# A change to a kernel

A Trainium2 kernel in raw Bass. Each change is traced through the code before it is run; then its result is given, and at the end why.

## The inputs

From the reference program:

~~~python
D_MODEL = 1024
BATCH = 1
SEQ = 256
DEPTH = 2
N_MIXERS = 4
N_HEADS = 8
HEAD_DIM = D_MODEL // N_HEADS
ROPE_THETA = 10000.0
Q_BLOCK = 128
HG_CHUNK = 64
DA_HALF = HEAD_DIM // 2
NSA_GROUPS = 2
NSA_HPG = N_HEADS // NSA_GROUPS
CMP_BLOCK = 32
CMP_STRIDE = 16
SLC_BLOCK = 64
SLC_TOPK = 16
WINDOW = 512
NSA_Q_BLOCK = 64
D_FF = 2816
N_EXPERTS = 8
TOP_K = 2
D_FF_EXPERT = 3584
MOE_BLOCK = 128
LN_EPS = 1e-5
NEG = -1e30
FORCE = 1e9
DEEPNORM_ALPHA = (2 * DEPTH) ** 0.25
DEEPNORM_BETA = (8 * DEPTH) ** -0.25
N_A_LAYERS = DEPTH // 2
N_B_LAYERS = DEPTH - N_A_LAYERS
CONV_WIDTH = 31
N_HEADS_2 = 16
HEAD_DIM_2 = D_MODEL // N_HEADS_2
D_FF_2 = 4 * D_MODEL
D_PLE = 256
EPS = 1e-6
NEG_BIG = -1e30
_drawn_inputs = setup_inputs
def setup_inputs(seed=0):
    out = dict(first_inputs(seed))
    for name, value in second_inputs(seed + 1).items():
        if name != "x":
            out[name + "_2"] = value
    return out
def setup_inputs(seed=0):
    import zlib
    import numpy as np
    out = dict(_drawn_inputs(seed))
    spreads = {}
    factors = {'hg_lb': 8.0,
     'hg_norm_g': 8.0,
     'da_norm_g': 8.0,
     'mix_norm_2': 3.388,
     'conv_b_pw1_2': 8.0,
     'conv_b_dw_2': 4.07,
     'conv_ln_g_2': 3.149,
     'conv_ln_b_2': 8.0,
     'conv_b_pw2_2': 2.697,
     'kv_norm_2': 6.17,
     'ple_norm_2': 8.0}
    for name, (base, spread) in spreads.items():
        noise = np.random.default_rng([zlib.crc32(name.encode()), seed]).standard_normal(out[name].shape)
        drawn = base * np.exp(spread * noise) if base else spread * noise
        out[name] = __import__('jax').numpy.asarray(drawn.astype(out[name].dtype))
    for name, factor in factors.items():
        out[name] = (out[name] * factor).astype(out[name].dtype)
    return out
~~~

## The kernel

This version passes the check below. Parts that the changes do not touch are left out, as marked.

~~~python
import math
from contextlib import ExitStack
import numpy as np
import concourse.bass as bass
from concourse import mybir
P = 128
D = 1024
SEQ = 256
NB = SEQ // P
KT = D // P
NH = 8
DEPTH = 2
W = 512
HALF = W // 2
D_FF, D_FFE = 2816, 3584
# ... lines 16 to 25 left out
SPLITS = 3
# ... lines 27 to 34 left out
C_ID, C_AID, C_CAUS = 0, P, 2 * P
# ... lines 36 to 46 left out
BLOCKS = [(b, q) for b in range(NB) for q in range(2)]
BLOCK = [range(2 * b, 2 * b + 2) for b in range(NB)]
# ... lines 49 to 81 left out
class Plan:
# ... lines 83 to 87 left out
        self.halves = []
        self.told = []
        self.used = self.sums = 0
    def new_chunks(self, n, loads):
        first = self.chunk
# ... lines 93 to 97 left out
    def use(self, chunk, part, told=None):
        if told is None:
            self.used += 1
            told = "used", self.used
# ... lines 102 to 108 left out
    def use_mlp(self, chunks, down, g0):
        self.sums += NB
        for u in range(len(chunks) + 1):
# ... lines 112 to 114 left out
            if u >= 1:
                for x in down[u - 1]:
                    last = u == len(chunks) and x is down[u - 1][-1]
# ... lines 118 to 126 left out
    def take_steps(self, turned):
        g, t = self.steps, []
        for x in turned:
            t.append(self.turns if x else None)
            self.turns += bool(x)
        self.steps += len(turned)
        return g, t
# ... lines 134 to 137 left out
def _program(nc, t, ctx):
    def sb(name, shape, dt=F32):
        return ctx.enter_context(nc.sbuf_tensor(name, shape, dt))
    def sem(name):
        return ctx.enter_context(nc.semaphore(name))
    acc = ctx.enter_context(nc.psum_tensor("acc", [P, 4, W], F32))
    up = ctx.enter_context(nc.psum_tensor("up", [P, 2, W], F32))
    tp = ctx.enter_context(nc.psum_tensor("tp", [P, 2, W], F32))
# ... lines 146 to 149 left out
    xTh = sb("xTh", [P, KT, SEQ], F32R)
    xTl = sb("xTl", [P, KT, SEQ], F32R)
    big = sb("big", [P, H_END])
    rows = big[:, 0:2 * D]
    stage = sb("stage", [P, 2, W])
    half = sb("half", [P, 2, W])
# ... lines 156 to 158 left out
    hTh = sb("hTh", [P, 2, W], F32R)
    hTl = sb("hTl", [P, 2, W], F32R)
# ... lines 161 to 171 left out
    sc = sb("sc", [P, NB, 8])
# ... lines 173 to 189 left out
    ident = cst[:, C_ID:C_ID + P]
# ... lines 191 to 202 left out
    flat = lambda a: a.rearrange("p a b -> p (a b)")
# ... lines 204 to 253 left out
    row_scale = [sc[:, b, 3:4] for b in range(NB)]
# ... lines 255 to 265 left out
    pl = Plan()
# ... lines 267 to 276 left out
    FF_UNITS = D_FF // HALF
# ... lines 278 to 280 left out
    g_ff, t_ff = pl.take_steps([1] * (FF_UNITS * NB))
# ... lines 282 to 291 left out
    EU = D_FFE // W
# ... lines 293 to 298 left out
    def counter(reg, first):
        def at(per, plus):
            n = first * per + plus
# ... lines 302 to 309 left out
    g_cv, t_cv = pl.take_steps([1] * 8)
# ... lines 311 to 315 left out
    after = []
    for i in range(DEPTH):
        d = {}
        if i == 1:
            d["T_q"] = pl.take_turns(4)
            d["c_k"] = pl.new_chunks(4, one(4))
            d["g_kv"], d["t_kv"] = pl.take_steps([1] * 4 + [0] * 4)
            pl.use_project([d["c_k"] + c for c in range(4)], d["g_kv"])
            d["T_q2"] = pl.take_turns(4)
            d["c_q"] = pl.new_chunks(2, one(2))
            d["g_q"], d["t_q"] = pl.take_steps([1] * 4)
            pl.use_project([d["c_q"] + c for c in range(2)], d["g_q"])
            d["T_o"] = pl.take_turns(4)
            d["c_o"] = pl.new_chunks(2, one(2))
# ... lines 330 to 338 stand in the diff
        pl.use_project([d["c_p"], d["c_p"] + 1], d["g_p"])
        after.append(d)
    w_ready = [sem(f"w_ready{s}") for s in range(RING)]
    s_hi = sem("s_hi")
    s_lo = sem("s_lo")
    s_used = sem("s_used")
# ... lines 345 to 359 left out
        sem(n) for n in ("ple_in", "ple_weights", "ple_turned", "ple_copied", "ple_product", "ple_out", "ple_kept", "ple_rows"))
    s_qz = sem("s_qz")
    s_ncz = sem("s_ncz")
    s_up = sem("s_up")
    s_act = sem("s_act")
    s_st = sem("s_st")
    s_T = sem("s_T")
    s_Te = sem("s_Te")
    s_acc = sem("s_acc")
# ... lines 369 to 372 left out
    a_ch = sem("a_ch")
    s_lbA, s_lbD = sem("s_lbA"), sem("s_lbD")
    hg_m, hg_e, hg_ab, hg_s, hg_sm, hg_o, hg_sq, hg_og = (
        sem(n) for n in ("hg_decay", "hg_exp", "hg_scaled", "hg_scores", "hg_masked", "hg_out", "hg_square", "hg_gated"))
    at_S, at_sm, at_e, at_w, at_T, at_Te, at_O, at_sq, at_og = (
# ... lines 378 to 383 stand in the diff
    moe = {n: sem(f"moe_{n}") for n in ("picked", "gath", "xgh", "xg", "turned", "pickT", "gate", "up", "act", "st", "T", "Th", "Te",
                                      "hi", "lo", "used", "down", "yeh", "yel", "give", "added", "row", "row_f", "row_no", "fetched")}
    m_ready = [sem(f"moe_ready{r}") for r in range(RAW)]
    cv_dw, cv_n = sem("conv_done"), sem("conv_normed")
    cv_diag, cv_tap, cv_sum = sem("conv_diagonals"), sem("conv_taps"), sem("conv_sums")
    f_L, f_T, f_A, f_D, f_C, f_CT, f_ct = (
        sem(n) for n in ("f_logits", "f_turned", "f_act", "f_vec", "f_sum", "f_sumT", "f_sumT_sb"))
# ... lines 391 to 397 left out
    at_mask = sem("mask_parts")
    s_y = sem("s_y")
    s_kept = sem("rows_kept")
    s_over = sem("s_over")
    p_ch = sem("p_ch")
# ... lines 403 to 408 stand in the diff
    block = ctx.enter_context(nc.Block())
    N_HGO, N_LN0, N_LN1, N_DAO, N_LN2 = (NB * i for i in range(5))
    N_CB, N_O, N_FIN = 5 * NB, 6 * NB, 7 * NB
    H_CV, H_F, H_G, H_Q, H_FIN = 0, (1, 4), (2, 5), 3, 6
    A_HG, A_FF, A_DA = 0, NB, 2 * NB
    A_PW2 = 3 * NB
    A_F0, A_O1, A_F1 = 4 * NB, 5 * NB, 6 * NB
    @block.sync
    def _(sp):
        ld = lambda out, in_, s: sp.dma_start(out, in_).then_inc(s, 16)
        kp = lambda w: w.rearrange("(k p) n -> p k n", p=P)
        def wait_slot(c):
            if RING <= c < c_after or c >= c_after + RING:
                sp.wait_ge(s_lo, pl.last_half[c - RING] + 1)
# ... lines 423 to 433 left out
        ld(ident, t["consts"][:, C_ID:C_ID + P], s_ident)
        for i, c in enumerate(HG_CHUNKS):
# ... lines 436 to 459 left out
        sp.wait_ge(s_acc, A_FF + NB)
# ... lines 461 to 467 left out
        def load_half(at, t_, p, w, k, cols_, n, waits=True):
            x = half_no(t_, p)
            if waits:
                sp.wait_ge(moe["lo"], at(PASS, x + 1))
# ... lines 472 to 476 left out
        def load_down(at, t_, p, w, u):
            for part in (1, 0) if u == 0 else (0, 1):
                load_half(at, t_, p + part, w, u * W + part * HALF, slice(0, D), 2, waits=u > 0 or part == 1)
# ... lines 480 to 489 left out
        sp.wait_ge(s_lo, before_moe)
# ... lines 491 to 501 left out
        for i in range(4):
            if i < RING:
                sp.wait_ge(moe["lo"], counter(n_extra, NE)(PASS, RAW - 5 + 2 * i))
# ... lines 505 to 535 left out
    def _(pool):
# ... lines 537 to 637 left out
    def _(act):
# ... lines 639 to 654 left out
        def split(n=1):
            nonlocal nsplit
            for _ in range(n):
                q = nsplit
                if q == last_split:
                    return
                c, part = pl.halves[q]
                if q == 0:
                    act.wait_ge(s_first, 16)
                    f(wh[:, 0, 0:D], raw_half(0)[:, 0:D], ACT.Copy).then_inc(s_qh, 1)
                    act.wait_ge(s_second, 16)
                    f(wh[:, 0, D:2 * D], raw_half(0)[:, D:2 * D], ACT.Copy).then_inc(s_hi, 1)
                    nsplit += 1
                    continue
                else:
                    act.wait_ge(w_ready[c % RING], pl.chunk_ready[c])
                if q >= SPLITS and not before_moe <= q < before_moe + SPLITS:
                    told, count = pl.told[q - SPLITS]
                    act.wait_ge(told_by[told], count)
                f(wh[:, q % SPLITS, :], raw_half(q), ACT.Copy).then_inc(s_hi, 1)
                nsplit += 1
        def turn_hi(tt, out, in_, **kw):
            act.wait_ge(s_T, tt + 1)
            f(out, in_, ACT.Copy, **kw).then_inc(s_Th, 1)
        def to_channels(t0, gain=None, order=BLOCKS, places=range(2 * NB), hi=xTh):
            for x in places:
                b, q = order[x]
                tt = t0 + x
# ... lines 683 to 691 left out
        def step_copy(tt, dst, chunk, b, nk=4):
            copy_turn(tt, dst[:, nk * chunk:nk * chunk + nk, b * P:(b + 1) * P],
                      tp[:, tt % 2, 0:nk * P].rearrange("p (k n) -> p k n", k=nk))
        def step_copy_halves(tt, chunk, b, scale=1.0):
# ... lines 696 to 701 left out
        def step_act(g, out, in_, func, **kw):
            act.wait_ge(s_up, g + 1)
            f(out, in_, func, **kw).then_inc(s_act, 1)
            acts[0] += 1
# ... lines 706 to 737 left out
        def row_roots(stage):
            for b in range(NB):
                act.wait_ge(s_ms, NB * stage + b + 1)
                f(sc[:, b, 1:2], sc[:, b, 0:1], ACT.Sqrt).then_inc(s_rt, 1)
        def rows_from_sums(a0, blocks=range(NB)):
            for b in blocks:
                act.wait_ge(s_acc, a0 + b + 1)
                for q in range(2):
                    f(h[:, b, q * W:(q + 1) * W], acc[:, 2 * b + q, :], ACT.Copy).then_inc(s_h, 1)
# ... lines 747 to 815 left out
        def mlp(g0, ts, gate, width, down_halves, scale=None, after_turns=None, by_block=False):
            for u in range(len(ts) // NB):
                if u > 0 or not by_block:
                    split()
                for b in range(NB):
                    if u == 0 and b == 1 and by_block:
                        split()
                    step_act(g0 + NB * u + b, half[:, b, 0:width], up[:, b, 0:width], gate,
                             **({} if scale is None else {"scale": scale[b]}))
                last = u == len(ts) // NB - 1
                split()
                if u >= 1:
                    split(down_halves - last)
                for b in range(NB):
                    tt = ts[NB * u + b]
                    turn_hi(tt, hTh[:, b, 0:width], tp[:, tt % 2, 0:width])
                if last and after_turns is not None:
                    after_turns()
                if last:
                    split()
# ... lines 836 to 839 left out
        mlp(g_ff, t_ff, ACT.Silu, HALF, 1, by_block=True)
# ... lines 841 to 925 left out
        def expert(at, before, following):
            for t_ in range(1, EU + 1):
# ... lines 928 to 932 left out
                down = 4 if t_ < EU or following is not None else 0
# ... lines 934 to 977 left out
        act.wait_ge(moe["down"], final(EU, EU - 1))
# ... lines 979 to 993 left out
        def conv_sum(i):
            k = CV_PE[i]
            act.wait_ge(cv_tap, CONV * (i + 1))
            f(cT[:, k, :], acc[:, i, 0:SEQ], ACT.Identity, bias=rowcols[:, 0, k:k + 1]).then_inc(cv_sum, 1)
        def diagonals(xs):
            for x in xs:
# ... lines 1000 to 1003 left out
                f(diag[:, x % DIAGS, :], ident, ACT.Copy, scale=wdw[:, CV_PE[x // CONV], x % CONV:x % CONV + 1]).then_inc(cv_diag, 1)
        for c in range(4):
# ... lines 1006 to 1011 left out
            for b in range(NB):
# ... lines 1013 to 1015 left out
                f(half[:, b, HALF:W], half[:, b, HALF:W], ACT.Sigmoid).then_inc(s_act, 1)
# ... lines 1017 to 1026 left out
        for b in range(NB):
            for q in range(2):
                tt = T_cback + 2 * b + q
                copy_turn(tt, ctm[:, b, q * W:(q + 1) * W], tp[:, tt % 2, :])
        layer_norms()
        for b in range(NB):
            for q in range(2):
                tt = T_cn + 2 * b + q
                act.wait_ge(s_T, tt + 1)
# ... lines 1036 to 1043 left out
        for i, d in enumerate(after):
            if i == 1:
# ... lines 1046 to 1049 left out
                for c in range(4):
                    split()
                    if c == 1:
                        act.wait_ge(f_L, 1)
                        f(few[0:NH2, :], acc[0:NH2, 3, 0:SEQ], ACT.Copy).then_inc(s_few, 1)
# ... lines 1055 to 1062 left out
                    if 1 <= c <= 2:
                        for b in range(NB):
                            tt = d["t_kv"][NB * (c - 1) + b]
                            act.wait_ge(s_T, tt + 1)
# ... lines 1067 to 1069 left out
                            ins.then_inc(s_Te, 1)
                    split()
                to_channels(d["T_q2"], 1, places=BLOCK[1])
                act.wait_ge(f_CT, 1)
                f(ncT[0:NH2, :], acc[0:NH2, 1, 0:SEQ], ACT.Copy, scale=-1.0).then_inc(f_ct, 1)
                act.wait_ge(f_ct, 1)
                act.wait_ge(s_Te, d["t_kv"][3] + 1)
# ... lines 1077 to 1087 left out
                for n in range(NA + 2):
# ... lines 1089 to 1092 left out
                    if 1 <= n <= NA:
                        m = n - 1
                        w = 2 * P * (m % NB + 1)
                        act.wait_ge(at_T, NA + m + 1)
                        f(half[:, m % 2, 0:w], tp[:, m % 2, 0:w], ACT.Copy).then_inc(at_Te, 1)
                to_channels(d["T_o"])
# ... lines 1099 to 1115 stand in the diff
            square_rows(H_G[i], 1)
            row_roots(H_G[i])
            warm_up(ACT.Sigmoid)
            act.wait_ge(s_r, NB * (H_G[i] + 1))
            for c in range(2):
                if c == 1:
# ... lines 1122 to 1125 left out
                for b in range(NB):
                    if c == 0 and b == 1:
                        split()
                    if i == 1 and c == 1 and b == 1:
                        for n in range(2):
                            act.wait_ge(s_up, d["g_p"] + 4 + n)
                            cols_ = slice(n * HALF, (n + 1) * HALF)
                            f(half[:, b, cols_], (up[:, b, 0:HALF], acc[:, 0, 0:HALF])[n], ACT.Sigmoid, scale=row_scale[b]).then_inc(s_act, 1)
# ... lines 1134 to 1136 left out
                    step_act(d["g_p"] + NB * c + b, half[:, b, :], up[:, b, :], ACT.Sigmoid, scale=row_scale[b])
# ... lines 1138 to 1143 left out
        for b in range(NB):
            act.wait_ge(s_ms, NB * H_FIN + b + 1)
            f(sc[:, b, 1:2], sc[:, b, 0:1], ACT.Sqrt).then_inc(s_rt, 1)
        act.wait_ge(s_fin0, 1)
        for b in range(NB):
            act.wait_ge(s_r, NB * H_FIN + b + 1)
            f(o[:, b, 0:W], o[:, b, 0:W], ACT.Copy, scale=row_scale[b]).then_inc(s_finA, 1)
    @block.vector
    def _(dve):
        V = nc.vector
# ... lines 1154 to 1160 left out
        def wait_act():
            acts[0] += 1
            dve.wait_ge(s_act, acts[0])
# ... lines 1164 to 1173 left out
        def begin_root(b, var, scale, eps):
            V.tensor_scalar(sc[:, b, 0:1], var, scale, eps, ALU.mult, ALU.add).then_inc(s_nD, 1)
            nst[0] += 1
            nst[1] += 1
        def end_root(b):
            dve.wait_ge(s_nA, nst[1])
            link(V.reciprocal(sc[:, b, 3:4], sc[:, b, 1:2]))
            return sc[:, b, 3:4]
        def root(b, var, scale, eps):
            begin_root(b, var, scale, eps)
            return end_root(b)
        def mean_squares(stage):
# ... lines 1186 to 1194 stand in the diff
        def layer_norm(src, a0=None, turned=None, between=None, gain=None, halves=False):
            nrows[0] += 32
            for b in range(NB):
                if a0 is not None:
                    dve.wait_ge(s_acc, a0 + b + 1)
                begin_root(b, stats(b, src[:, b, :]), 1.0, LN_EPS)
                if b == 1 and turned is not None and between is None:
                    to_channels(turned, gain, places=BLOCK[0])
# ... lines 1203 to 1205 left out
                link(V.scalar_tensor_tensor(h[:, b, :], src[:, b, :], mv[:, b, 0:1], rows[:, 0:D], ALU.subtract, ALU.mult))
                if halves:
                    for q in range(2):
                        at = slice(q * W, (q + 1) * W)
                        V.scalar_tensor_tensor(h[:, b, at], h[:, b, at], r, rows[:, D + q * W:D + (q + 1) * W],
                                               ALU.mult, ALU.add).then_inc(s_h, 1)
# ... lines 1212 to 1214 left out
                if b == 0 and between is not None:
                    between()
                    if turned is not None:
                        to_channels(turned, gain, places=BLOCK[0])
            if halves:
                dve.wait_ge(s_h, 2 * NB)
# ... lines 1221 to 1224 left out
        def split(n=1):
            nonlocal nsplit
            for _ in range(n):
                q = nsplit
                if q == last_split:
                    return
                if q == 0:
                    for x, ready, done in ((0, s_qh, s_ql), (D, s_hi, s_lo)):
                        dve.wait_ge(ready, 1)
                        V.tensor_tensor(wl[:, 0, x:x + D], raw_half(0)[:, x:x + D], wh[:, 0, x:x + D].bitcast(F32),
                                        ALU.subtract).then_inc(done, 1)
                    nsplit += 1
                    continue
                dve.wait_ge(s_hi, q + 1)
                V.tensor_tensor(wl[:, q % SPLITS, :], raw_half(q), wh[:, q % SPLITS, :].bitcast(F32),
                                ALU.subtract).then_inc(s_lo, 1)
                nsplit += 1
# ... lines 1242 to 1246 left out
        def turn_lo(out, hi, in_):
            wait_turn()
            V.tensor_tensor(out, in_, hi.bitcast(F32), ALU.subtract).then_inc(s_Te, 1)
        def to_channels(t0, gain=None, src=None, order=BLOCKS, places=range(2 * NB), parts=(xTh, xTl)):
            for i in places:
                b, q = order[i]
                tt = t0 + i
                at = slice(4 * q, 4 * q + 4), slice(b * P, (b + 1) * P)
                hi, lo = (x[:, at[0], at[1]] for x in parts)
# ... lines 1256 to 1258 left out
                else:
# ... lines 1260 to 1263 left out
                    ins.then_inc(s_Te, 1)
        dve.sem_inc(moe["lo"], RAW)
# ... lines 1266 to 1271 left out
        def scaled(n):
            j, b = n // NB, n % NB
            dve.wait_ge(hg_e, n + 1)
            if n == 0:
                dve.wait_ge(s_Te, T_hgo)
# ... lines 1277 to 1287 left out
        for i, c in enumerate(HG_CHUNKS):
            if i < 7:
                split()
            for b in range(NB):
# ... lines 1292 to 1299 left out
                if c in (2, 3):
# ... lines 1301 to 1306 left out
                    dve.sem_inc(s_st, 1)
                elif c < 2:
                    V.tensor_copy(st, hf).then_inc(s_st, 1)
                elif c < 6:
                    V.tensor_copy(v[:, b, (c - 4) * W:(c - 3) * W], hf).then_inc(s_st, 1)
                else:
                    V.tensor_tensor(o[:, b, (c - 6) * W:(c - 5) * W].rearrange("p (j n) -> p j n", n=P),
                                    hf.rearrange("p (j n) -> p j n", n=P),
                                    gn[:, :].unsqueeze(1).broadcast_to([P, 4, P]), ALU.mult).then_inc(s_st, 1)
# ... lines 1316 to 1327 left out
            if i == 0:
# ... lines 1329 to 1333 left out
                V.tensor_tensor(e3[:, 0:3, :], e3[:, 0:3, :], e3[:, 3:4, :].broadcast_to([P, 3, KT]), ALU.subtract).then_inc(s_lbD, 1)
# ... lines 1335 to 1338 left out
            elif i == 6:
                dve.wait_ge(hg_fh, 1)
                V.tensor_tensor(lf_first[1], lf[:, 0, 0:W], lf_first[0].bitcast(F32), ALU.subtract).then_inc(hg_fl, 1)
# ... lines 1342 to 1381 left out
        def mlp(g0, ts, width, off, down_halves, scale=None, after_turns=None, by_block=False):
            for u in range(len(ts) // NB):
                if u > 0 or not by_block:
                    split()
                for b in range(NB):
                    s = NB * u + b
                    if u == 0 and b == 1 and by_block:
                        split()
                    wait_act()
                    if u >= 1:
                        dve.wait_ge(s_T, ts[s - NB] + 1)
                    if scale is None:
                        ins = V.tensor_tensor(stage[:, b, 0:width], half[:, b, 0:width], up[:, b, off:off + width], ALU.mult)
                    else:
                        ins = V.scalar_tensor_tensor(stage[:, b, 0:width], up[:, b, off:off + width], scale[b],
                                                     half[:, b, 0:width], ALU.mult, ALU.mult)
                    ins.then_inc(s_st, 1)
                last = u == len(ts) // NB - 1
                split()
                if u >= 1:
                    split(down_halves - last)
                for b in range(NB):
                    turn_lo(hTl[:, b, 0:width], hTh[:, b, 0:width], tp[:, ts[NB * u + b] % 2, 0:width])
                if last and after_turns is not None:
                    after_turns()
                if last:
                    split()
# ... lines 1409 to 1422 left out
        mlp(g_ff, t_ff, HALF, HALF, 1, by_block=True)
# ... lines 1424 to 1565 left out
        def expert(at, before, following, column, by_dma=False):
            for t_ in range(1, EU + 1):
# ... lines 1568 to 1579 left out
                down = 4 if t_ < EU or following is not None else 0
# ... lines 1581 to 1609 left out
        expert(start, None, counter(0, 1), slice(1, 2), by_dma=True)
# ... lines 1611 to 1645 left out
        for s in range(8):
# ... lines 1647 to 1649 left out
            dve.wait_ge(s_up, g + 1)
# ... lines 1651 to 1659 left out
            V.tensor_tensor(stage[:, g % 2, 0:HALF], hf[:, 0:HALF], hf[:, HALF:W], ALU.mult).then_inc(s_st, 1)
# ... lines 1661 to 1663 left out
            if b == NB - 1:
                if c < 3:
                    split()
                if c >= 2:
                    dve.wait_ge(s_Te, t_cv[1] + 1)
# ... lines 1669 to 1671 left out
        dve.wait_ge(s_Te, t_cv[5] + 1)
# ... lines 1673 to 1677 left out
        for b in range(NB):
            dve.wait_ge(s_Te, T_cback + 2 * b + 2)
            r = root(b, stats(b, ctm[:, b, :]), 1.0, RMS_EPS)
            V.tensor_scalar(ctm[:, b, :], ctm[:, b, :], mv[:, b, 0:1], r, ALU.subtract, ALU.mult).then_inc(s_norm, 1)
# ... lines 1682 to 1685 left out
        for b in range(NB):
            dve.wait_ge(s_acc, A_PW2 + b + 1)
            for q in range(2):
                at = slice(q * W, (q + 1) * W)
                V.tensor_tensor(h[:, b, at], acc[:, 2 * b + q, :], rows[:, at], ALU.add).then_inc(s_h, 1)
        for i, d in enumerate(after):
            if i == 1:
# ... lines 1693 to 1696 left out
                for s in range(8):
# ... lines 1698 to 1702 left out
                    dve.wait_ge(s_up, g + 1)
# ... lines 1704 to 1709 left out
                    V.tensor_scalar(dst, up[:, g % 2, :], row_scale[b], None, ALU.mult).then_inc(s_st, 1)
# ... lines 1711 to 1731 left out
                for s in range(4):
# ... lines 1733 to 1735 left out
                    dve.wait_ge(s_up, g + 1)
                    if s >= 2:
                        dve.wait_ge(s_T, d["t_q"][s - 2] + 1)
                    V.tensor_scalar(stage[:, g % 2, :], up[:, g % 2, :], HD2 ** -0.5, row_scale[s % NB], ALU.mult, ALU.mult).then_inc(s_st, 1)
                    if s == 1:
                        split()
                for n in range(NA + 3):
                    if n < NA:
# ... lines 1744 to 1748 left out
                        for c in range(2):
                            ins = V.scalar_tensor_tensor(at_s[:, n % 2, c, 0:w], score_banks(n)[:, c, 0:w],
                                                         cb[:, b, 2 * j + c:2 * j + c + 1], causal[:, SEQ - w:SEQ],
                                                         ALU.add, ALU.add)
                        masked = mark(ins)
                    if 1 <= n <= NA:
                        m = n - 1
                        dve.wait_ge(at_e, NA + m + 1)
                        V.reciprocal(fx[:, 6, 0, 2 * (m % 4):2 * (m % 4) + 2], att[:, m % 2, 2:4]).then_inc(at_w, 1)
# ... lines 1758 to 1768 left out
                        V.tensor_tensor(o[:, b, j * P:(j + 1) * P].rearrange("p (c n) -> p c n", c=2),
                                        acc[:, m % 2, 0:P].rearrange("p (c n) -> p c n", c=2),
                                        a.unsqueeze(2).broadcast_to([P, 2, HD2]), ALU.mult).then_inc(at_og, 1)
                dve.wait_ge(at_og, 2 * NA)
                dve.sem_inc(s_norm, NB)
# ... lines 1774 to 1786 stand in the diff
            split(1)
            dve.wait_ge(s_pr, 16 * (i + 1))
            for s in range(4):
                g, c, b = d["g_p"] + s, s // NB, s % NB
                if s in (1, 2):
# ... lines 1792 to 1798 left out
                if i == 1 and s == 3:
                    for n in range(2):
                        cols_ = slice(n * HALF, (n + 1) * HALF)
                        hb = h[:, b, c * W + n * HALF:c * W + (n + 1) * HALF]
                        wait_act()
                        link(V.tensor_tensor(stage[:, g % 2, cols_], half[:, g % 2, cols_],
                                             p_rows[:, b, c * W + n * HALF:c * W + (n + 1) * HALF], ALU.mult))
                        link(V.tensor_tensor(hb, hb, stage[:, g % 2, cols_], ALU.add))
                        V.scalar_tensor_tensor(stage[:, g % 2, cols_], hb, 1.0, hb, ALU.mult, ALU.mult,
                                               accum_out=sc[:, b, 2 + 3 * n:3 + 3 * n]).then_inc(s_last, 1)
                    continue
                wait_act()
                link(V.tensor_tensor(stage[:, g % 2, :], half[:, g % 2, :], p_rows[:, b, c * W:(c + 1) * W], ALU.mult))
                hb = h[:, b, c * W:(c + 1) * W]
                link(V.tensor_tensor(hb, hb, stage[:, g % 2, :], ALU.add))
                dve.sem_inc(s_st, 1)
                dve.sem_inc(s_h, 1)
# ... lines 1816 to 1819 left out
                if i == 1 and s == 2:
                    for x in range(NB):
                        dve.wait_ge(s_sq, NB * H_FIN + x + 1)
                        link(V.tensor_scalar(sc[:, x, 6:7], sc[:, x, 4:5], 1.0 / D, RMS_EPS, ALU.mult, ALU.add))
        def last_mean(b):
            if b == 0:
                dve.wait_ge(s_sq, NB * H_FIN + NB + 1)
            else:
                dve.wait_ge(s_last, 2)
# ... lines 1829 to 1835 stand in the diff
            V.scalar_tensor_tensor(o[:, b, W:D], h[:, b, W:D], row_scale[b], rows[:, D + W:2 * D], ALU.mult, ALU.mult).then_inc(s_finD, 1)
        last_mean(0)
        last_mean(1)
        last_scale(0)
        last_scale(1)
        last_rows(0)
        last_rows(1)
    @block.tensor
    def _(pe):
        mm = nc.tensor.matmul
        def turn_bank(tt):
            if tt >= 2:
                pe.wait_ge(s_Te, tt - 1)
        def turn_place(t0, src, x, order=BLOCKS):
            b, q = order[x]
            tt = t0 + x
            turn_bank(tt)
            for k in range(4):
                ins = nc.tensor.transpose(tp[:, tt % 2, k * P:(k + 1) * P], src[:, b, (4 * q + k) * P:(4 * q + k + 1) * P], ident)
            ins.then_inc(s_T, 1)
        def keep_busy(bank, n):
            for _ in range(n):
                mm(bank[:, 0:P], ident, ident, start=True, stop=True)
        def turn_block(t0, src, b, ready):
            ready(b)
            for x in BLOCK[b]:
# ... lines 1862 to 1869 left out
        def split_product(out, x_hi, x_lo, w_hi, w_lo, start, stop):
            mm(out, x_hi, w_hi, start=start, stop=False)
            mm(out, x_hi, w_lo, start=False, stop=False)
            return mm(out, x_lo, w_hi, start=False, stop=stop)
        def few_columns(n, w_hi, w_lo, done, bank=up[:, 0, :]):
# ... lines 1875 to 1880 left out
        def next_half(n):
            nonlocal uses
            q = uses
            uses += 1
            return q, [w[:, q % SPLITS, :].rearrange("p (k n) -> p k n", k=n) for w in (wh, wl)]
        def half_products(out, b, w, part, start=True, second=None, first_block=None):
            hi, lo = (a[:, :, b * P:(b + 1) * P] for a in (xTh, xTl)) if b > 0 or first_block is None else first_block
# ... lines 1888 to 1894 left out
        def turn_step(g, tt, nk):
            pe.wait_ge(s_st, g + 1)
            turn_bank(tt)
            for k in range(nk):
                ins = nc.tensor.transpose(tp[:, tt % 2, k * P:(k + 1) * P], stage[:, g % 2, k * P:(k + 1) * P], ident)
            ins.then_inc(s_T, 1)
        def xT_ready(b, t0):
            pe.wait_ge(s_Te, t0 + 2 * b + 2)
        def xT_part(t0, order, b, part):
            pe.wait_ge(s_Te, t0 + order.index((b, part)) + 1)
        def unit(g0, c, t0, behind=None, order=BLOCKS, middle=None, bank_read=s_st, first_block=None, last_by_half=False):
            for part in range(2):
                q, w = next_half(4)
                if q == 0:
                    pe.wait_ge(s_ql, 1)
                else:
                    pe.wait_ge(s_lo, q + 1)
                for b in range(NB):
                    g = g0 + NB * c + b
                    if c == 0 and t0 is not None:
                        xT_part(t0, order, b, part)
                    if part == 0 and g >= 2:
                        pe.wait_ge(bank_read, g - 1)
                    if last_by_half and b == NB - 1:
                        for n, bank in enumerate((up[:, g % 2, 0:HALF], acc[:, 0, 0:HALF])):
                            ins = half_products(bank, b, [a[:, :, n * HALF:(n + 1) * HALF] for a in w], part)
                            if part == 1:
                                ins.then_inc(s_up, 1)
                        continue
                    ins = half_products(up[:, g % 2, :], b, w, part,
                                        second=(lambda: pe.wait_ge(s_lo, 1)) if q == 0 and b == 0 else None, first_block=first_block)
                    if part == 1:
                        ins.then_inc(s_up, 1)
                    if b == 0 and middle is not None:
                        middle(part)
                if part == 0:
                    ins.then_inc(s_used, 1)
                    if behind is not None:
                        behind(c - 1)
        def unit_by_block(g0, t0, enter, first_block=None):
            halves = [next_half(4) for _ in range(2)]
            for b in range(NB):
                g = g0 + b
                enter(b, 0)
                if g >= 2:
                    pe.wait_ge(s_st, g - 1)
                for part, (q, w) in enumerate(halves):
                    if part == 1:
                        enter(b, 1)
                    pe.wait_ge(s_lo, q + 1)
                    xT_part(t0, BLOCKS, b, part)
                    ins = half_products(up[:, g % 2, :], b, w, part, first_block=first_block)
                    if part == 1:
                        ins.then_inc(s_up, 1)
                    elif b == NB - 1:
                        ins.then_inc(s_used, 1)
# ... lines 1951 to 1966 left out
        def residual(scale, blocks=range(NB)):
            for b in blocks:
                for n in range(2):
                    mm(acc[:, 2 * b + n, :], scale, h[:, b, n * W:(n + 1) * W], start=True, stop=False)
        def out_product(t0):
            for part in range(2):
                q, w = next_half(4)
                pe.wait_ge(s_lo, q + 1)
# ... lines 1975 to 1977 left out
                ins.then_inc(s_used, 1)
            halves = [next_half(4) for _ in range(2)]
            for b in range(NB):
                for part, (q, w) in enumerate(halves):
                    pe.wait_ge(s_lo, q + 1)
# ... lines 1983 to 1987 left out
        def mlp(g0, ts, t0, tiles, down_halves, enter=None, order=BLOCKS, before_last=None, inside_last=None):
            units = len(ts) // NB
            def down(u, b, w, x, ready, inside=None):
                if ready:
                    pe.wait_ge(s_Te, ts[NB * u + b] + 1)
                for k in range(2):
                    if k == 1 and inside is not None:
                        inside()
                    t_ = slice((2 * x + k) * P, (2 * x + k + 1) * P)
                    for n in range(2):
                        c_ = slice(n * W, (n + 1) * W)
                        ins = split_product(acc[:, 2 * b + n, :], hTh[:, b, t_], hTl[:, b, t_], w[0][:, k, c_], w[1][:, k, c_],
                                            False, u == units - 1 and x == down_halves - 1 and k == 1)
                return ins
            def turns(u):
                for b in range(NB):
                    turn_step(g0 + NB * u + b, ts[NB * u + b], tiles)
            for u in range(units + 1):
                if u == 0 and enter is not None:
                    unit_by_block(g0, t0, enter)
                elif u < units:
                    unit(g0, u, t0, behind=turns if u == 1 else None, order=order)
                if 1 <= u < units:
                    for x in range(down_halves):
                        q, w = next_half(2)
                        pe.wait_ge(s_lo, q + 1)
                        for b in range(NB):
                            ins = down(u - 1, b, w, x, x == 0)
                        ins.then_inc(s_used, 1)
                if 1 <= u < units:
                    turns(u)
            if before_last is not None:
                before_last()
            halves = [next_half(2) for _ in range(down_halves)]
            for b in range(NB):
                for x, (q, w) in enumerate(halves):
                    pe.wait_ge(s_lo, q + 1)
                    ins = down(units - 1, b, w, x, x == 0, inside_last if b == 1 and x == 0 else None)
                    if x == down_halves - 1:
                        ins.then_inc(s_acc, 1)
                    elif b == NB - 1:
                        ins.then_inc(s_used, 1)
# ... lines 2030 to 2158 left out
        for n, bank in enumerate((acc[:, 0, :], acc[:, 1, :], up[:, 1, :])):
# ... lines 2160 to 2214 left out
        def gate_products(at, t_, experts=None):
# ... lines 2216 to 2229 left out
        def down_products(at, t_, p, before):
# ... lines 2231 to 2233 left out
            for part in range(2):
                w_hi, w_lo = split_ready(at, t_, p + part, 2)
                for n in range(2):
                    for k in range(2):
                        kk = 2 * part + k
                        t_k, c_ = slice(kk * P, (kk + 1) * P), slice(n * W, (n + 1) * W)
# ... lines 2240 to 2253 left out
        def expert(at, before, following, by_dma=False):
# ... lines 2255 to 2297 left out
        def rows_ready(stage):
            return lambda x: pe.wait_ge(s_h, 2 * NB * stage + x + 1)
        def turn_ready(t0, stage, places, order=BLOCKS):
            for x in places:
                rows_ready(stage)(x)
                turn_place(t0, h, x, order)
# ... lines 2304 to 2324 left out
        def first_taps():
            pe.wait_ge(s_Te, t_cv[3] + 1)
            taps(0)
        project(g_cv, t_cv, 4, T_cv, 2, enter_cv, before_last=first_taps)
        pe.wait_ge(s_Te, t_cv[5] + 1)
        taps(1)
        pe.wait_ge(s_Te, T_cback)
# ... lines 2332 to 2335 left out
        for b in range(NB):
            for q in range(2):
                tt = T_cback + 2 * b + q
# ... lines 2339 to 2345 left out
        for i, d in enumerate(after):
            if i == 1:
# ... lines 2348 to 2358 left out
                def gate_totals(part):
                    if part == 1:
# ... lines 2361 to 2366 left out
                        mm(acc[:, 0, NH2:2 * NH2], tri, lg[:, 1, :], start=False, stop=True).then_inc(f_C, 1)
# ... lines 2368 to 2382 left out
                def fox_scores(n, j, b):
                    if b == 0 and j % 4 == 0:
                        pe.wait_ge(s_Te, d["t_q"][1 if j == 0 else 3] + 1)
                    w = P * (b + 1)
                    for c in range(2):
                        ins = mm(score_banks(n)[:, c, 0:w], qz[c][:, j, b * P:(b + 1) * P], kz[c][:, j, 0:w], start=True, stop=True)
                    return ins
                def fox_turns(m, b):
                    for c in range(2):
                        for kb in range(b + 1):
                            at = (c * (b + 1) + kb) * P
                            ins = nc.tensor.transpose(tp[:, m % 2, at:at + P], at_p[:, m % 2, c, kb * P:(kb + 1) * P], ident)
                    return ins
                def fox_outs(m, j, b):
                    for c in range(2):
                        for kb in range(b + 1):
                            at = (c * (b + 1) + kb) * P
                            ins = mm(acc[:, m % 2, c * HD2:(c + 1) * HD2], half[:, m % 2, at:at + P],
                                     v[:, kb, (2 * j + c) * HD2:(2 * j + c + 1) * HD2], start=(kb == 0), stop=(kb == b))
                    return ins
                attention(NA, fox_scores, fox_turns, fox_outs, at_sm)
                residual(ident, [1])
                turn_rows(d["T_o"], o, normed(N_O))
                residual(ident, [0])
# ... lines 2407 to 2414 stand in the diff
            def turn_first(part):
                if part == 1:
                    turn_ready(after[1]["T_q"], H_Q, range(2), COLUMNS)
            project(d["g_p"], [None] * 4, 2, d["T_g"], 4, enter_gate, last_by_half=i == 1, middle=lambda c: turn_first if i == 0 and c == 1 else None)
USED = ["x", "hg_w_in", "hg_lb", "hg_norm_g", "hg_w_out", "da_w_in", "da_lam", "da_norm_g", "da_w_out",
# ... lines 2420 to 2424 left out
def declare(nc, inputs):
# ... lines 2426 to 2432 left out
    t["out"] = nc.dram_tensor("out", (1, SEQ, D), F32, kind="ExternalOutput").ap()
# ... lines 2434 to 2441 left out
~~~

## The check

Each version is built for the chip and then run in the instruction-level simulator with its race detector on. The run must end, and the outputs must be finite and agree with the reference within bounds. A version can fail by a data race, a semaphore race, a deadlock, NaN or inf, wrong values, a read of memory that it has not written, or a refusal by the build. The simulator fills memory that was never written with NaN and refuses most reads of bytes that still belong to an earlier tile.

## Change 1, to the kernel above

~~~diff
--- before.py
+++ after.py
@@ -330,9 +330,10 @@
             pl.use_out(d["c_o"])
         d["T_f"] = pl.take_turns(4)
         d["c_f"] = pl.new_chunks(16, one(16))
-        d["g_ff"], d["t_ff"] = pl.take_steps([1] * 16)
+        d["g_ff"], d["t_ff"] = pl.take_steps([1] * NB + [0] * 14)
         pl.use_mlp([d["c_f"] + 2 * u for u in range(8)],
                    [[(d["c_f"] + 2 * u + 1, x) for x in range(2)] for u in range(8)], d["g_ff"])
+        d["a_ff"] = NB * (8 + FF_UNITS) + i * (16 + 2 * NB)
         d["T_g"] = pl.take_turns(4)
         d["c_p"] = pl.new_chunks(2, one(2))
         d["g_p"], _ = pl.take_steps([0] * 4)
@@ -378,6 +379,7 @@
         sem(n) for n in ("at_scores", "at_masked", "at_exp", "at_weights", "at_turned", "at_copied", "at_out",
                          "at_square", "at_kept"))
     s_hn = sem("s_hn")
+    s_hid_hi, s_hid = sem("hidden_high"), sem("hidden_low")
     s_last = sem("last_squares")
     s_h, s_sq, s_ms, s_rt, s_r = (sem(n) for n in ("rows_ready", "squared", "mean_square", "root", "row_scale"))
     s_rl, s_rp, s_ra, s_rd = sem("router_logits"), sem("router_places"), sem("router_act"), sem("router_done")
@@ -403,6 +405,16 @@
     s_out = sem("s_out")
     s_fin0, s_finA, s_finD = (sem(n) for n in ("last_gained", "last_first_half", "last_second_half"))
     told_by = {"used": s_used, "up": s_up, "acc": s_acc}
+    def hidden(u, tile, tokens=slice(0, SEQ)):
+        if u == 7:
+            return [a[:, tile, tokens] for a in (xTh, xTl)]
+        at = tile % 2 * SEQ
+        return [a[:, tile // 2, at + tokens.start:at + tokens.stop] for a in (hTh, hTl)]
+    def hidden_pair(u, x):
+        if u == 7:
+            return [flat(a[:, 2 * x:2 * x + 2, :]) for a in (xTh, xTl)]
+        return [a[:, x, :] for a in (hTh, hTl)]
+    hidden_no = lambda i, u, x: 14 * i + 2 * (u - 1) + x + 1
     def raw_half(q):
         c, part = pl.halves[q]
         return ring[:, c % RING, part * (CH // 2):(part + 1) * (CH // 2)]
@@ -1099,17 +1111,40 @@
                 split(2)
                 rows_from_sums(A_O1)
             to_channels(d["T_f"], 3 + i)
-            split(1)
+            split(2)
+            hidden_freed = lambda u, x: pl.told[pl.halves.index((d["c_f"] + 2 * (u - 1) + 1, 1 if u == 1 else x))]
+            def activated(u, x):
+                g = d["g_ff"] + NB * u + x
+                act.wait_ge(s_st, g - 1)
+                step_act(g, half[:, x, :], up[:, x, :], ACT.Relu)
+            def squared(u, x):
+                act.wait_ge(s_act, d["a_ff"] + NB * u + x + 1)
+                if u < 7:
+                    told, count = hidden_freed(u, x)
+                    act.wait_ge(told_by[told], count)
+                f(hidden_pair(u, x)[0], half[:, x, :], ACT.Square).then_inc(s_hid_hi, 1)
+            for b in range(NB):
+                if b == 1:
+                    split()
+                step_act(d["g_ff"] + b, half[:, b, :], up[:, b, :], ACT.Relu)
+            split()
+            for b in range(NB):
+                tt = d["t_ff"][b]
+                turn_hi(tt, hTh[:, b, :], tp[:, tt % 2, :])
             mean_squares(H_F[i])
-            row_roots(H_F[i])
-            split(1)
-            act.wait_ge(s_r, NB * (H_F[i] + 1))
-            mlp(d["g_ff"], d["t_ff"], ACT.Relu, W, 2, row_scale, by_block=True)
-            a0 = A_F1 if i else A_F0
-            rows_from_sums(a0, [0])
+            for u in range(1, 8):
+                split()
+                for x in range(2):
+                    activated(u, x)
+                    if u == 7:
+                        squared(u, x)
+                split(2 if u == 7 else 3)
+                if u < 7:
+                    for x in range(2):
+                        squared(u, x)
+            split()
             to_channels(d["T_g"], 5 + i, places=BLOCK[0])
             split(1)
-            rows_from_sums(a0, [1])
             square_rows(H_G[i], 0)
             split(1)
             to_channels(d["T_g"], 5 + i, places=BLOCK[1])
@@ -1186,9 +1221,11 @@
             for b in range(NB):
                 dve.wait_ge(s_sq, NB * stage + b + 1)
                 V.tensor_scalar(sc[:, b, 0:1], sc[:, b, 2:3], 1.0 / D, RMS_EPS, ALU.mult, ALU.add).then_inc(s_ms, 1)
+        def rooted(stage, b):
+            dve.wait_ge(s_rt, NB * (stage - sum(x < stage for x in H_F)) + b + 1)
         def row_scales(stage):
             for b in range(NB):
-                dve.wait_ge(s_rt, NB * stage + b + 1)
+                rooted(stage, b)
                 V.reciprocal(row_scale[b], sc[:, b, 1:2]).then_inc(s_r, 1)
             dve.wait_ge(s_r, NB * (stage + 1))
         nrows = [0]
@@ -1774,13 +1811,46 @@
                 to_channels(d["T_o"])
                 split(2)
             to_channels(d["T_f"], 3 + i)
-            split(1)
+            split(2)
+            def squared(x):
+                wait_act()
+                V.tensor_tensor(stage[:, x, :], half[:, x, :], half[:, x, :], ALU.mult).then_inc(s_st, 1)
+            def low(u, x):
+                hi, lo = hidden_pair(u, x)
+                dve.wait_ge(s_st, d["g_ff"] + NB * u + x + 1)
+                dve.wait_ge(s_hid_hi, hidden_no(i, u, x))
+                V.tensor_tensor(lo, stage[:, x, :], hi.bitcast(F32), ALU.subtract).then_inc(s_hid, 1)
+            def sums_scaled(b):
+                dve.wait_ge(s_acc, (A_F1 if i else A_F0) + b + 1)
+                for q in range(2):
+                    hb = h[:, b, q * W:(q + 1) * W]
+                    V.scalar_tensor_tensor(hb, acc[:, 2 * b + q, :], row_scale[b], hb, ALU.mult, ALU.add).then_inc(s_h, 1)
+            for b in range(NB):
+                if b == 1:
+                    split()
+                squared(b)
+            split()
+            for b in range(NB):
+                turn_lo(hTl[:, b, :], hTh[:, b, :], tp[:, d["t_ff"][b] % 2, :])
             mean_squares(H_F[i])
-            row_scales(H_F[i])
-            split(1)
-            mlp(d["g_ff"], d["t_ff"], W, 0, 2, row_scale, by_block=True)
+            dve.wait_ge(s_ms, NB * (H_F[i] + 1))
+            for b in range(NB):
+                V.reciprocal(row_scale[b], sc[:, b, 0:1]).then_inc(s_r, 1)
+            for u in range(1, 8):
+                split()
+                for x in range(2):
+                    squared(x)
+                    if u == 7:
+                        low(u, x)
+                split(2 if u == 7 else 3)
+                if u < 7:
+                    for x in range(2):
+                        low(u, x)
+            split()
+            sums_scaled(0)
             to_channels(d["T_g"], 5 + i, places=BLOCK[0])
             split(1)
+            sums_scaled(1)
             to_channels(d["T_g"], 5 + i, places=BLOCK[1])
             mean_squares(H_G[i])
             row_scales(H_G[i])
@@ -1829,7 +1899,7 @@
                 link(V.scalar_tensor_tensor(sc[:, b, 6:7], sc[:, b, 2:3], 1.0 / D, sc[:, b, 6:7], ALU.mult, ALU.add))
             V.scalar_tensor_tensor(sc[:, b, 0:1], sc[:, b, 5:6], 1.0 / D, sc[:, b, 6:7], ALU.mult, ALU.add).then_inc(s_ms, 1)
         def last_scale(b):
-            dve.wait_ge(s_rt, NB * H_FIN + b + 1)
+            rooted(H_FIN, b)
             V.reciprocal(row_scale[b], sc[:, b, 1:2]).then_inc(s_r, 1)
             dve.wait_ge(s_r, NB * H_FIN + b + 1)
         def last_rows(b):
@@ -2407,8 +2477,65 @@
                 out_product(d["T_o"])
             for b in range(NB):
                 turn_ready(d["T_f"], H_F[i], BLOCK[b])
-                residual(ident, [b])
-            mlp(d["g_ff"], d["t_ff"], d["T_f"], 4, 2, inside_last=lambda: turn_ready(d["T_g"], H_G[i], BLOCK[0]))
+            def hidden_unit(u):
+                for part in range(2):
+                    q, w = next_half(4)
+                    pe.wait_ge(s_lo, q + 1)
+                    for tile in range(4):
+                        if part == 0 and tile % 2 == 0:
+                            pe.wait_ge(s_act, d["a_ff"] + NB * u + tile // 2 - 1)
+                        out = up[:, tile // 2, tile % 2 * SEQ:(tile % 2 + 1) * SEQ]
+                        cols_ = slice(tile * P, (tile + 1) * P)
+                        for k in range(4):
+                            first = part == 0 and k == 0 and tile % 2 == 0
+                            last = part == 1 and k == 3 and tile % 2 == 1
+                            x = 4 * part + k
+                            mm(out, w[0][:, k, cols_], xTh[:, x, :], start=first, stop=False)
+                            mm(out, w[0][:, k, cols_], xTl[:, x, :], start=False, stop=False)
+                            ins = mm(out, w[1][:, k, cols_], xTh[:, x, :], start=False, stop=last)
+                        if part == 1 and tile % 2 == 1:
+                            ins.then_inc(s_up, 1)
+                    if part == 0:
+                        ins.then_inc(s_used, 1)
+                        if u == 1:
+                            for b in range(NB):
+                                turn_step(d["g_ff"] + b, d["t_ff"][b], 4)
+            def down(u, b, w, x, inside=None):
+                if u == 0 and x == 0:
+                    pe.wait_ge(s_Te, d["t_ff"][b] + 1)
+                if u > 0 and b == 0:
+                    pe.wait_ge(s_hid, hidden_no(i, u, x))
+                for k in range(2):
+                    if k == 1 and inside is not None:
+                        inside()
+                    tile = 2 * x + k
+                    if u == 0:
+                        hi, lo = (a[:, b, tile * P:(tile + 1) * P] for a in (hTh, hTl))
+                    else:
+                        hi, lo = hidden(u, tile, slice(b * P, (b + 1) * P))
+                    for n in range(2):
+                        c_ = slice(n * W, (n + 1) * W)
+                        ins = split_product(acc[:, 2 * b + n, :], hi, lo, w[0][:, k, c_], w[1][:, k, c_],
+                                            (u, tile) == (0, 0), (u, tile) == (7, 3))
+                return ins
+            unit(d["g_ff"], 0, d["T_f"])
+            for u in range(1, 8):
+                hidden_unit(u)
+                for x in range(2):
+                    q, w = next_half(2)
+                    pe.wait_ge(s_lo, q + 1)
+                    for b in range(NB):
+                        ins = down(u - 1, b, w, x)
+                    ins.then_inc(s_used, 1)
+            halves = [next_half(2) for _ in range(2)]
+            for b in range(NB):
+                for x, (q, w) in enumerate(halves):
+                    pe.wait_ge(s_lo, q + 1)
+                    ins = down(7, b, w, x, (lambda: turn_ready(d["T_g"], H_G[i], BLOCK[0])) if b == 1 and x == 0 else None)
+                    if x == 1:
+                        ins.then_inc(s_acc, 1)
+                    elif b == NB - 1:
+                        ins.then_inc(s_used, 1)
             def enter_gate(b, part):
                 if (b, part) == (0, 1):
                     turn_ready(d["T_g"], H_G[i], BLOCK[1])
~~~

### Trace

1. Hunks in order.
- Plan: `take_steps([1] * NB + [0] * 14)` leaves two transposes in the feed-forward part; `a_ff` is a base count of `s_act`.
- Semaphores `s_hid_hi`, `s_hid`.
- Helpers `hidden`, `hidden_pair`, `hidden_no` over `hTh/hTl` and, for unit 7, `xTh/xTl`.
- ScalarE: Relu into `half`, Square into the hidden buffer; no `row_roots(H_F)`, no `rows_from_sums` here.
- VectorE: `rooted` renumbers `s_rt`; squares into `stage`, low parts, reciprocal of `sc[:, b, 0:1]`, `sums_scaled` into `h` with `s_h`; `last_scale` uses `rooted`.
- TensorE: residual by identity removed; `hidden_unit` writes features by tokens into `up`; `down` reads the hidden buffer.

2. Algebra. Before, Relu(r·y) times r·y gave r²·relu(y)². Now the products carry relu(y)², and `hb = acc * row_scale + hb` applies `row_scale = 1/(ms+eps)`, which is r². The residual is `in1=hb`, so removing `residual(ident, [b])` is matched. One PSUM input only, so `scalar_tensor_tensor` is legal. The values agree.

3. Layout of unit u≥1. `mm(out, w[0][:, k, cols_], xTh[:, x, :])` gives 128 features by 256 tokens. Tiles 0,1 go to bank `up[:,0]`, columns 0:256 and 256:512; tiles 2,3 to `up[:,1]`. `hidden(u, 3, tokens 128:256)` is `hTh[:, 1, 384:512]`, which is where column 256+128 of pair 1 lands. In unit 7, `flat(xTh[:, 2:4, :])` puts tile 3 at `xTh[:, 3, :]`. The down weight row tile is `2 * x + k`, equal to the tile number. Consistent.

4. Written bits. `first` is true only for tile 0 or 2, part 0, k=0. That start clears the whole 2 KiB bank's bits; tile 1 follows with start False and finds clear bits, so it overwrites, then accumulates in part 1. This is the disjoint-column idiom that the Trainium skill's PSUM page allows. In `acc`, start is at `(u, tile) == (0, 0)` for each of four separate banks. The `acc` readers before it are covered, since `turn_ready(d["T_f"]...)` waited for all four `s_h` rows.

5. Do the counts of halves still match? ScalarE: 2 + 1 + 1, then six trips of 1+3, unit 7's 1+2, and 1: 32. VectorE: the same 32. The old text gave 1+1+2+24+3+1 = 32. Told counts: `s_used` after part 0, `s_up` by tile 3 of part 1, `s_used` per down half, `s_acc` last: the same order as the removed `mlp`.

6. Can the splits deadlock? Local halves: unit u is 4u−2, 4u−1; down u−1 is 4u, 4u+1. Let a halves be split ahead at entry. The last `split()` is half 31+a and waits on half 28+a. With a=2 that is half 30, told after `inside` at b=1, which needs `s_h` from `sums_scaled(0)` behind that split. Does a reach 2? The old `mlp` made the same 32nd split ahead of `rows_from_sums(a0, [0])` with the same `inside_last`, so a=2 would have hung it; a is at most 1.
With a=1: trip 1 splits 5 (needs 2), then 6,7,8 (need 3,4,5); `squared(1,x)` needs 5. Trip 2 splits 9 (needs 6), then 10,11,12 (need 7,8,9), where 8 and 9 need `s_hid` of unit 1, sent at the end of trip 1. Unit 7 splits 29, 30, 31, 32, needing 26 to 29, and `hid(6)` precedes. No cycle.

7. Is `hTh` overwritten while read? For u=1 the wait is on half `(c_f + 1, 1)`, the last down half of unit 0, which reads both blocks; right, since unit 0 is laid out by block. For u=2..6, x waits on `(c_f + 2(u-1) + 1, x)`, the only reader of `hTh[:, x]` on TensorE. `hTl` is written after `s_hid_hi`, so it follows the same wait.

8. Unit 7 writes `xTh` while unit 7 may run. `activated(7, 0)` passes at tile 1 of part 1; tiles 2,3 of part 1 still read `xTh`. They read `x = 4 * part + k`, tiles 4..7, whereas pairs 0 and 1 are tiles 0..3, read only in part 0, already finished in TensorE order. The bytes are disjoint. Later, `to_channels(d["T_g"], ..., places=BLOCK[0])` writes tokens 0:128 after transposes that follow all of `down(7, 0, ...)`; block 1's follow `down(7, 1, ...)`.

9. `half` and `stage`. `activated` waits `s_st >= g - 1`: for u=1, x=0 that is step g_ff done, so VectorE has read `half[:, 0]`. ScalarE's own Square is earlier in its FIFO. `stage` from unit 0 is read by `turn_step`; VectorE's `turn_lo` follows those transposes before `squared` of unit 1. `low` waits `s_st` for its own write and `s_hid_hi` number 14i+2(u−1)+x+1; seven units of two give 14 a layer.

10. `up` reuse hangs on `d["a_ff"] + NB * u + tile // 2 - 1`. For u=1: a_ff+1 before bank 0, a_ff+2 before bank 1; for u=7: a_ff+13, a_ff+14. Offsets are right, if the base is. Base for i=0 is 2·(8+11)=38. The first `mlp` gives 22 and the conv loop's printed Sigmoid gives 8, leaving 8 for the first mixer, whose activation lines are left out. Eight would fit two of its four chunk pairs passing through ScalarE. The step to i=1 is 16+4=20: sixteen Relus and four gate steps, and the `i == 1` chunk loops print no `s_act`. The base cannot be confirmed from print. Too small would be a race on `up`; too large, a hang.

11. `s_rt`: stages 1 and 4 drop out, so stages 0,2,3,5,6 map to 0,1,2,3,4, and both waiters use `rooted`. `s_ms` and `s_r` still count at H_F. `row_scale` has no direct `s_r` wait before `sums_scaled`; `low` waits on `s_st` of VectorE instructions issued after the reciprocal, on a strict FIFO engine, well before. Closed by that wait.

12. `h`: TensorE's T_f transposes precede `s_acc`; ScalarE's squares at H_F precede `s_sq`, which VectorE's `mean_squares` waits for. Two `s_h` a block, four in all, replace ScalarE's four. Whether `square_rows` waits on `s_h` is in left-out lines; the same helpers serve rows that VectorE writes after the convolution. Bank use: `sums_scaled(0)` reads acc banks 0,1 while `down(7,1)` writes 2,3.

13. Weighing. No printed line yields a fault. The riskiest access is unit 7's overwrite of `xTh`, closed by `x = 4 * part + k`. The remaining doubt is the constant in `a_ff`, whose failure would be a race on `up`. The forecast is a pass.

Verdict before the run: it passes the check (chance of passing: 70 in 100).

### Result

The version failed with a data race.

~~~text
PsumBankConflict: PSUM bank conflict (core 0): Activation READ(up) and the earlier PE WRITE(up) both use PSUM bank 4, partitions 0-31, and nothing orders them: the earlier instruction is PE instruction #7915 and engine Activation is only synchronized with PE instructions through #7896.
Prior Instruction I-13892 :  PE Matmult out=[dt.float32@up_set:[[1024, 128], [1, 256]]] in=[dt.float32r@xTh_set+512:[[2048, 128], [1, 256]], dt.float32r@wh_set+5120:[[6144, 128], [1, 128]]] start_tensor_calc=False stop_tensor_calc=False tile_size=(128, 128) tile_position=(0, 0) 
Current Instruction I-3448 : ACT Activation wait:S[s_up]>=59 out=[dt.float32@half_set:[[1024, 128], [1, 512]]] in=[dt.float32@up_set:[[1024, 128], [1, 512]], 0, 1, 0] func=ActivationFunctionType.Relu  update:S[s_act]++1
~~~

## Trying a fix

Step 10 left the base of `a_ff` open; the message shows it too low. `wh_set+5120` with `xTh_set+512` is k=2, tile 0, part 0 of a `hidden_unit`. PE #7915 lies 19 past #7896: twelve products for block 1 of `unit`, then the seventh of `hidden_unit(1)`. So Activation's `s_up>=59` is unit 0's first Relu, still reading bank 4. `s_act` >= `a_ff`+1 must have passed on an older increment: `NB * (8 + FF_UNITS)` is 38, likely without the convolution's eight. ScalarE's `squared` rests on the same base. Both waits need a trusted number. `s_st` is numbered by step, and VectorE raises it after `wait_act()`, so it proves the Relu done without counting left-out activations.

~~~diff
--- before.py
+++ after.py
@@ -334,5 +334,4 @@
         pl.use_mlp([d["c_f"] + 2 * u for u in range(8)],
                    [[(d["c_f"] + 2 * u + 1, x) for x in range(2)] for u in range(8)], d["g_ff"])
-        d["a_ff"] = NB * (8 + FF_UNITS) + i * (16 + 2 * NB)
         d["T_g"] = pl.take_turns(4)
         d["c_p"] = pl.new_chunks(2, one(2))
@@ -1119,5 +1118,5 @@
                 step_act(g, half[:, x, :], up[:, x, :], ACT.Relu)
             def squared(u, x):
-                act.wait_ge(s_act, d["a_ff"] + NB * u + x + 1)
+                act.wait_ge(s_st, d["g_ff"] + NB * u + x + 1)
                 if u < 7:
                     told, count = hidden_freed(u, x)
@@ -2484,5 +2483,5 @@
                     for tile in range(4):
                         if part == 0 and tile % 2 == 0:
-                            pe.wait_ge(s_act, d["a_ff"] + NB * u + tile // 2 - 1)
+                            pe.wait_ge(s_st, d["g_ff"] + NB * u + tile // 2 - 1)
                         out = up[:, tile // 2, tile % 2 * SEQ:(tile % 2 + 1) * SEQ]
                         cols_ = slice(tile * P, (tile + 1) * P)
~~~

Before reusing a bank, TensorE now waits for VectorE's square of that bank's previous step, which follows its Relu. ScalarE's Square waits for the same step's `s_st`. VectorE's square itself waits only for the Relu, and the splits and each `low` ahead of it need nothing that comes after it, so no cycle appears, also in unit 7. The step numbering is already used by `activated`, `low` and `turn_step`. The remaining risk is a second fault hidden behind this one, around left-out helpers such as `square_rows`; a pass is more likely. Chance of passing: 77 in 100.

The patched version failed with a data race.

~~~text
RaceCondition: Single-core race (core 0)
WRITE(half) without proper synchronization with prior op READ(half) which is Activation instruction #1114, but this WRITE is only synchronized with Activation instructions through #1112.
Prior Instruction I-3487 : ACT Activation wait:S[s_used]>=52 out=[dt.float32r@hTh_set:[[1024, 128], [1, 512]]] in=[dt.float32@half_set:[[1024, 128], [1, 512]], 0, 1, 0] func=ActivationFunctionType.Square  update:S[hidden_high]++1
Current Instruction I-3496 : ACT Activation wait:S[s_up]>=63 out=[dt.float32@half_set:[[1024, 128], [1, 512]]] in=[dt.float32@up_set:[[1024, 128], [1, 512]], 0, 1, 0] func=ActivationFunctionType.Relu  update:S[s_act]++1
~~~

### A second try, on top of the first

The bank conflict is gone, and a second fault that it hid shows. `s_up>=63` is step 62, four past step 58: the first Relu of unit 2, which overwrites `half[:, 0]`. Prior I-3487 is unit 1's Square reading the same half into `hTh`. In `activated`, `s_st >= g - 1` proves only the older Relu and VectorE's read. The Square comes later, and nothing observes its `hidden_high`; ScalarE's issue order, on which step 9 leaned, does not satisfy the check. `Relu` must wait for `s_hid_hi` of the previous unit's pair. VectorE has the same slip: `low(u - 1, x)` reads `stage[:, x]`, then `squared(x)` overwrites it with no wait for `s_hid`. Unit 0 has neither read, so both waits start at unit 2.

~~~diff
--- before.py
+++ after.py
@@ -1115,4 +1115,6 @@
             def activated(u, x):
                 g = d["g_ff"] + NB * u + x
+                if u > 1:
+                    act.wait_ge(s_hid_hi, hidden_no(i, u - 1, x))
                 act.wait_ge(s_st, g - 1)
                 step_act(g, half[:, x, :], up[:, x, :], ACT.Relu)
@@ -1839,4 +1841,6 @@
                 split()
                 for x in range(2):
+                    if u > 1:
+                        dve.wait_ge(s_hid, hidden_no(i, u - 1, x))
                     squared(x)
                     if u == 7:
~~~

Each new wait counts an increment of an instruction already issued earlier on the same engine, so neither can close a cycle, provided the earlier instruction can run. `hidden_no` gives 14 counts a layer, with the pair's own number. After unit 7, the `T_g` transposes follow `s_hid`, so the gate's writes to `half` and `stage` are ordered. Left-out helpers around `h`, `sc` and the square scratch may still hold a third fault; a pass is likelier. Chance of passing: 77 in 100.

The patched version passed the check.

The runs confirm that the bank conflict went with the `s_st` waits and the race on `half` with the second patch. ScalarE's new Square wait and VectorE's `s_hid` wait were not tested alone; the patched version was not run on a chip. The first patch cures the bank conflict, giving up a bank's reuse during VectorE's square. The second orders the overwrite of `half` as the check demands; both instructions are in ScalarE's in-order queue, so the runs do not show that a chip needs that wait. "nothing observes its `hidden_high`" is false: `low` waits for it; the next Relu did not. "likely without the convolution's eight" was a guess at left-out lines.

## Why change 1 failed

The PSUM page gives the collision rule: TensorE may not write a bank and quadrant that ScalarE is reading. The old `unit` kept this with `pe.wait_ge(bank_read, g - 1)` on `s_st`. A chip is harmed too: nothing stops the matmul overwriting unread sums, and overlapping accesses return wrong data. The second rule is the check's: between compute instructions, an overwrite needs an observed completion of the earlier read, even on one engine.

The trace in hindsight. Step 10 found the wait and named the race, then split the count wrongly. It said the base was "leaving 8 for the first mixer", two of four chunk pairs. The printed VectorE loop over `HG_CHUNKS` has branches up to `(c - 6) * W`, likely eight chunks for two blocks; the literal 8 in the formula is then those chunks, 16 + 22, with the 8 convolution Sigmoids that the step itself counted left over. Step 13 then said "No printed line yields a fault", though the printed formula for `a_ff` was one, and let an unresolved base pass.

Step 10 also missed where a short base first bites. With one half split ahead (step 6), unit 1's first half is ready before unit 0's Relu, so no `s_lo` wait holds TensorE back. For later units the needed split follows `activated`, which likely hid the error there.

The Square's wait rested on the same base, which steps 7 and 9 never tested; no run shows whether it alone would have failed.

Step 9 trusted FIFO order alone for `half`, and the second run shows that this reuse fails. It did not examine `stage` past unit 1, where `low` reads what the next `squared` overwrites. The patched version waits there too, but no run shows whether that reuse fails without the wait.

To carry over. When a change turns a running semaphore into absolute counts, add up every earlier increment of it, including ones issued outside the usual helper as in the convolution, and compare with the constant. Test the first reuse of each bank separately, since other waits may cover later ones. For each buffer that one engine reads and later overwrites, find the wait that counts the read; issue order alone did not pass here.
